# A change to a kernel

A Trainium2 kernel in raw Bass. Each change is traced through the code before it is run; then its result is given, and at the end why.

## The inputs

From the reference program:

~~~python
D_MODEL = 1024
BATCH = 1
SEQ = 1024
DEPTH = 2
CHUNK = 64
Q_BLOCK = 128
F32 = jnp.float32
HEAD_DIM = 64
N_HEADS_SB = 8
N_HEADS_FOX = 8
FORGET_BIAS = 3.0
N_HEADS_DSA = 16
DSA_LATENT = 192
DSA_ROPE = 64
DSA_KEY_DIM = DSA_ROPE + DSA_LATENT
DSA_V_HEAD = 64
IDX_HEADS = 16
IDX_DIM = 64
IDX_TOPK = 256
IDX_SCALE = (IDX_HEADS * IDX_DIM) ** -0.5
ROPE_THETA = 500000.0
D_FF = 2816
CONV_WIDTH = 3
LN_EPS = 1e-5
ALPHA = (2 * DEPTH) ** 0.25
BETA = (8 * DEPTH) ** -0.25
W_IN_AB = 3 * (N_HEADS_SB + N_HEADS_FOX) * HEAD_DIM + N_HEADS_FOX
W_IN_C = N_HEADS_DSA * DSA_KEY_DIM + DSA_ROPE + DSA_LATENT + IDX_HEADS * IDX_DIM + IDX_DIM + IDX_HEADS
kernel_name = 'hybrid_stickbreak_fox_dsa_convffn'
_drawn_inputs = setup_inputs
def setup_inputs(seed: int = 0) -> dict:
    key = jax.random.key(seed)
    ks = jax.random.split(key, 32)
    nrm = lambda k, shape, scale: jax.random.normal(k, shape, F32) * scale
    offsets = jax.random.randint(ks[1], (BATCH, 1), 0, 4096, dtype=jnp.int32)
    positions = (offsets + jnp.arange(SEQ, dtype=jnp.int32)[None, :]).astype(jnp.int32)
    inp = {'x': nrm(ks[0], (BATCH, SEQ, D_MODEL), 1.0), 'positions': positions}
    d_in = D_MODEL ** -0.5
    inp['l0_w_in'] = nrm(ks[2], (D_MODEL, W_IN_AB), d_in)
    inp['l0_b_f'] = FORGET_BIAS + nrm(ks[3], (N_HEADS_FOX,), 0.1)
    inp['l0_w_o'] = nrm(ks[4], (D_MODEL, D_MODEL), d_in * BETA)
    inp['l0_ln1_g'] = 1.0 + nrm(ks[5], (D_MODEL,), 0.02)
    inp['l0_ln1_b'] = nrm(ks[6], (D_MODEL,), 0.02)
    inp['l0_w_up'] = nrm(ks[7], (D_MODEL, 2 * D_FF), d_in)
    inp['l0_conv_w'] = nrm(ks[8], (CONV_WIDTH, D_FF), CONV_WIDTH ** -0.5)
    inp['l0_conv_b'] = nrm(ks[9], (D_FF,), 0.02)
    inp['l0_w_down'] = nrm(ks[10], (D_FF, D_MODEL), D_FF ** -0.5 * BETA)
    inp['l0_ln2_g'] = 1.0 + nrm(ks[11], (D_MODEL,), 0.02)
    inp['l0_ln2_b'] = nrm(ks[12], (D_MODEL,), 0.02)
    inp['l1_w_in'] = nrm(ks[13], (D_MODEL, W_IN_C), d_in)
    inp['l1_w_uv'] = nrm(ks[14], (N_HEADS_DSA, DSA_LATENT, DSA_V_HEAD), DSA_LATENT ** -0.5)
    inp['l1_w_o'] = nrm(ks[15], (N_HEADS_DSA * DSA_V_HEAD, D_MODEL), (N_HEADS_DSA * DSA_V_HEAD) ** -0.5 * BETA)
    inp['l1_ln1_g'] = 1.0 + nrm(ks[16], (D_MODEL,), 0.02)
    inp['l1_ln1_b'] = nrm(ks[17], (D_MODEL,), 0.02)
    inp['l1_w_up'] = nrm(ks[18], (D_MODEL, 2 * D_FF), d_in)
    inp['l1_conv_w'] = nrm(ks[19], (CONV_WIDTH, D_FF), CONV_WIDTH ** -0.5)
    inp['l1_conv_b'] = nrm(ks[20], (D_FF,), 0.02)
    inp['l1_w_down'] = nrm(ks[21], (D_FF, D_MODEL), D_FF ** -0.5 * BETA)
    inp['l1_ln2_g'] = 1.0 + nrm(ks[22], (D_MODEL,), 0.02)
    inp['l1_ln2_b'] = nrm(ks[23], (D_MODEL,), 0.02)
    return inp
def setup_inputs(seed=0):
    import zlib
    import numpy as np
    out = dict(_drawn_inputs(seed))
    spreads = {}
    factors = {'l0_b_f': 64.0,
     'l0_conv_b': 8.0,
     'l0_ln2_g': 2.688,
     'l1_ln1_g': 2.785,
     'l1_ln1_b': 2.782,
     'l1_conv_b': 8.0,
     'l1_ln2_g': 7.971,
     'l1_ln2_b': 8.211}
    for name, (base, spread) in spreads.items():
        noise = np.random.default_rng([zlib.crc32(name.encode()), seed]).standard_normal(out[name].shape)
        drawn = base * np.exp(spread * noise) if base else spread * noise
        out[name] = __import__('jax').numpy.asarray(drawn.astype(out[name].dtype))
    for name, factor in factors.items():
        out[name] = (out[name] * factor).astype(out[name].dtype)
    return out
~~~

## The kernel

This version passes the check below. Parts that the changes do not touch are left out, as marked.

~~~python
import numpy as np
from contextlib import ExitStack
import concourse.bass as bass
from concourse import mybir
F32 = mybir.dt.float32
BF16 = mybir.dt.bfloat16
I32 = mybir.dt.int32
ALU = mybir.AluOpType
ACT = mybir.ActivationFunctionType
AX = mybir.AxisListType
P = 128
D_MODEL = 1024
SEQ = 1024
DEPTH = 2
KT = D_MODEL // P
# ... lines 16 to 46 left out
TURN_LAG = {"sb": 3, "fox": 3}
# ... lines 48 to 57 left out
def trailing(pair, slot, kind, prev, lag, after_turn=None):
    def behind(k):
        return lag if after_turn is None else TURN_LAG[k] + after_turn
# ... lines 61 to 78 left out
        for slot, _ in pieces:
# ... lines 80 to 88 left out
        slot = self.slot(n)
        return self.base[slot] + i * self.per_iter[slot] + self.order[n]
    def used(self, n, i):
        slot = self.slot(n)
        return self.used_base[slot] + i * self.per_iter[slot] + self.order[n]
def program(nc, t_in, out):
    with ExitStack() as ctx:
        start = (nc.sbuf_base + 63) // 64 * 64
        KB = 1024
        limit = nc.sbuf_usable_end - start
        def sb(name, shape, dt, at):
            size = int(np.prod(shape[1:])) * (2 if dt == BF16 else 4)
            assert at + size <= limit, (name, at + size, limit)
            return nc.alloc_sbuf_tensor_at(name, shape, dt, offset=start + at)
        class Room:
            def __init__(self, at):
                self.at = at
            def __call__(self, name, shape, dt):
                t = sb(name, shape, dt, self.at)
# ... lines 108 to 125 left out
        assert keep.at <= 3 * KB
        wroom = Room(3 * KB)
# ... lines 128 to 135 left out
        arena = wroom.at
# ... lines 137 to 203 left out
            slot = feed.slot(n)
            pe.wait_ge(w_split[slot], feed.use(n, i) + 1)
            for k in range(k0, k1):
                wh = w_hi[slot][:, (k - k0) * P:(k - k0 + 1) * P]
                wl = w_lo[slot][:, (k - k0) * P:(k - k0 + 1) * P]
                for m, (w, a) in enumerate(((wh, act_hi), (wh, act_lo), (wl, act_hi))):
                    for h in range(2):
                        mm = pe.matmul(ps[:, bank + h, :], w, a[:, k, h * HALF:(h + 1) * HALF],
                                       start=(first and k == k0 and m == 0),
                                       stop=(last and k == k1 - 1 and m == 2))
            mm.then_inc(w_used[slot], 1)
        def row_product(pe, feed, n, bank, act_hi, act_lo, b, k, tiles):
            slot = feed.slot(n)
            rows = slice(b * P, (b + 1) * P)
            for m, (a, w) in enumerate(((act_hi, w_hi), (act_hi, w_lo), (act_lo, w_hi))):
                for h in range(2):
                    mm = pe.matmul(ps[:, bank + h, :], a[:, k, rows], w[slot][:, h * HALF:(h + 1) * HALF],
                                   start=(k == 0 and m == 0), stop=(k == tiles - 1 and m == 2))
            return mm
        def opening_product(pe, slot, slots, feed, act_hi, act_lo, tiles_ready, banks_read):
            if slot not in slots:
                return
            at, count = slots.index(slot), len(slots)
            for unit in range(2 * SLOTS * at // count, 2 * SLOTS * (at + 1) // count):
                n, j = unit // 2, unit % 2
                if unit == 0:
                    pe.wait_ge(*tiles_ready)
                    pe.wait_ge(*banks_read)
                if j == 0:
                    pe.wait_ge(w_split[feed.slot(n)], feed.use(n, 0) + 1)
                row_product(pe, feed, n, 2 * j, act_hi, act_lo, LATE_BLOCKS[j], n, KT)
        def product_part(pe, feed, n, h, ks):
            slot, bank = feed.slot(n), 2 * n
            for k in ks:
                wh, wl = w_hi[slot][:, k * P:(k + 1) * P], w_lo[slot][:, k * P:(k + 1) * P]
                for m, (w, a) in enumerate(((wh, xt_hi), (wh, xt_lo), (wl, xt_hi))):
                    mm = pe.matmul(ps[:, bank + h, :], w, a[:, k, h * HALF:(h + 1) * HALF],
                                   start=(k == 0 and m == 0), stop=(k == KT - 1 and m == 2))
            return mm
        def phase(sync, gpsimd, tensor, scalar, vector):
            return dict(sync=sync, gpsimd=gpsimd, tensor=tensor, scalar=scalar, vector=vector)
        def run_phases(*phases):
            with nc.Block() as block:
                @block.sync
                def _(sp):
                    for p in phases:
                        p["sync"](sp)
                @block.gpsimd
                def _(pool):
                    for p in phases:
                        p["gpsimd"](pool)
                @block.tensor
                def _(pe):
                    for p in phases:
                        p["tensor"](pe)
                @block.scalar
                def _(act):
                    for p in phases:
                        p["scalar"](act)
                @block.vector
                def _(dve):
                    for p in phases:
                        p["vector"](dve)
        room = Room(arena)
        xt_f = room("xt_f", [P, KT, SEQ], F32)
        wf_f = room("wf_f", [P, KT, 8], F32)
        wf_hi = room("wf_hi", [P, KT, 8], BF16)
        wf_lo = room("wf_lo", [P, KT, 8], BF16)
        gate_b = room("gate_b", [8, 1], F32)
        low = Room(res_at)
        cum_rows = low("cum_rows", [96, SEQ], BF16)
# ... lines 275 to 282 stand in the diff
        s_xt = [sem(f"xt_loaded{k}") for k in range(KT)]
        s_xh, s_xl = sem("xt_hi_written"), sem("xt_lo_written")
        s_const = sem("const_step")
        s_wfh, s_wfl = sem("wf_hi_written"), sem("wf_lo_written")
        s_tab, s_sin, s_tabst = sem("table_step"), sem("table_sin"), sem("table_stored")
        s_gmm, s_gact, s_gdve = sem("gate_product"), sem("gate_act"), sem("gate_dve")
        CONST_STEPS, GATE_STEPS, QK_COPIES = 9, 10, 6
        inv_2pi = float(np.float32(1 / (2 * np.pi)))
        pi_a = 6.28125
        rest = 2 * np.pi - pi_a
        pi_b = float(np.floor(rest * 2 ** 17) / 2 ** 17)
        pi_c = float(np.float32(rest - pi_b))
        magic = 1.5 * 2 ** 23
        pi_max = 3.1415925
        def start_sync(sp):
            sp.dma_start(xt_f[:, 0, :], t_in["xt"][:, 0, :]).then_inc(s_xt[0], 16)
            load_piece(sp, feed_qkv, 0, 0)
            for k in range(2, KT, 2):
                sp.dma_start(xt_f[:, k, :], t_in["xt"][:, k, :]).then_inc(s_xt[k], 16)
            for n in (1, 2):
                load_piece(sp, feed_qkv, n, 0)
        def start_scalar(act):
            act.dma_start(wf_f[:, :, :], t_in["l0_wf"]).then_inc(s_wf, 16)
            act.dma_start(gate_b[:, :], t_in["l0_bf"]).then_inc(s_wf, 16)
            for k in range(1, KT, 2):
                act.dma_start(xt_f[:, k, :], t_in["xt"][:, k, :]).then_inc(s_xt[k], 16)
            for k in range(KT):
                act.wait_ge(s_xt[k], 16)
                act.activation(xt_hi[:, k, :], xt_f[:, k, :], ACT.Copy).then_inc(s_xh, 1)
            act.preload_act_table_set("natural_log_exp_and_others")
            act.wait_ge(s_gmm, 1)
            act.wait_ge(s_wf, 32)
            act.activation(gate_x[:, :], banks(0)[0:8, :], ACT.Identity, bias=gate_b[:, 0:1]).then_inc(s_gact, 1)
            act.wait_ge(s_gact, 1)
            act.activation(gate_a[:, :], gate_x[:, :], ACT.Abs).then_inc(s_gact, 1)
            act.wait_ge(s_gact, 2)
            act.activation(gate_a[:, :], gate_a[:, :], ACT.Exp, scale=-1.0).then_inc(s_gact, 1)
            act.wait_ge(s_gact, 3)
            act.activation(gate_a[:, :], gate_a[:, :], ACT.Ln, bias=1.0).then_inc(s_gact, 1)
        def start_gpsimd(pool):
            steps = 0
            def done(ins):
                nonlocal steps
                steps += 1
                ins.then_inc(s_const, 1)
            done(pool.memset(ident[:, :], 0.0))
            done(pool.memset(ident_b[:, :], 0.0))
            done(pool.memset(mask_strict[:, :], 0.0))
            done(pool.memset(mask_causal[:, :], 0.0))
            done(pool.memset(ones[:, :], 1.0))
            pool.wait_ge(s_const, 5)
            for m in (ident, ident_b):
                done(pool.affine_select(out=m[:, :], in_=m[:, :], compare_op=ALU.not_equal, fill=1.0,
                                        base=0, pattern=[[-1, P]], channel_multiplier=1))
            done(pool.affine_select(out=mask_strict[:, :], in_=mask_strict[:, :], compare_op=ALU.is_gt,
                                    fill=MASKED, base=0, pattern=[[-1, P]], channel_multiplier=1))
            done(pool.affine_select(out=mask_causal[:, :], in_=mask_causal[:, :], compare_op=ALU.is_ge,
                                    fill=MASKED, base=0, pattern=[[-1, P]], channel_multiplier=1))
            pool.wait_ge(s_wf, 32)
            pool.tensor_copy(wf_hi[:, :, :], wf_f[:, :, :]).then_inc(s_wfh, 1)
            pool.wait_ge(s_wfh, 1)
            pool.tensor_tensor(wf_lo[:, :, :], wf_f[:, :, :], wf_hi[:, :, :], ALU.subtract).then_inc(s_wfl, 1)
            split_piece(pool, feed_qkv, 0, 0)
            split_piece(pool, feed_qkv, 1, 0)
            split_piece(pool, feed_qkv, 2, 0)
        def start_tensor(pe):
            pe.wait_ge(s_wfl, 1)
            for k in range(KT):
                pe.wait_ge(s_xl, k + 1)
                for h in range(2):
                    for m, (w, a) in enumerate(((wf_hi, xt_hi), (wf_hi, xt_lo), (wf_lo, xt_hi))):
                        mm = pe.matmul(ps[0:8, h, :], w[:, k, :], a[:, k, h * HALF:(h + 1) * HALF],
                                       start=(k == 0 and m == 0), stop=(k == KT - 1 and m == 2))
                if k == KT - 1:
                    mm.then_inc(s_gmm, 1)
                for e in range(2):
                    proj_half(pe, e, 0, [k])
        def start_vector(dve):
            for hh in range(2):
                other = slice((1 - hh) * HEAD_DIM, (2 - hh) * HEAD_DIM)
                dve.memset(q_ext[hh][other, :], -1.0 / SB_SCALE).then_inc(s_half, 1)
                dve.memset(k_ext[hh][other, :], 0.0).then_inc(s_half, 1)
            for k in range(KT):
                dve.wait_ge(s_xh, k + 1)
                dve.tensor_tensor(xt_lo[:, k, :], xt_f[:, k, :], xt_hi[:, k, :], ALU.subtract).then_inc(s_xl, 1)
            gstep = 0
            def gthen(ins):
                nonlocal gstep
# ... lines 371 to 385 stand in the diff
        stay = [low(f"stay{b}", [P, SEQ], F32) for b in range(2)]
        prob = [low(f"prob{b}", [P, SEQ], F32) for b in range(2)]
        assert low.at <= arena
        room = Room(arena)
        mix_hi = room("mix_hi", [P, KT, SEQ], BF16)
        mix_lo = room("mix_lo", [P, KT, SEQ], BF16)
        prob += [room(f"prob{b}", [P, SEQ], F32) for b in range(2, 4)]
        take += [room(f"take{b}", [P, SEQ], F32) for b in range(2, 4)]
        q_both, k_twice, q_ext, k_ext = [[room(f"{n}{hh}", [P, SEQ], BF16) for hh in range(2)]
                                         for n in ("q_both", "k_twice", "q_ext", "k_ext")]
        nq_hi, nq_lo, nk_hi, nk_lo = [room(n, [P, SEQ], BF16) for n in ("nq_hi", "nq_lo", "nk_hi", "nk_lo")]
        v_both = [room(f"v_both{hh}", [P, TB, P], BF16) for hh in range(2)]
        nv_hi, nv_lo = [room(n, [P, TB, P], BF16) for n in ("nv_hi", "nv_lo")]
        scratch = Room(xt_at)
        rope_rows = scratch("rope_rows", [P, 4], F32)
        pos_i = scratch("pos_i", [P, SEQ], I32)
        pos_f, angle, turns, rope_c, rope_s = [scratch(n, [P, SEQ], F32) for n in
            ("pos_f", "angle", "turns", "rope_c", "rope_s")]
        pt_hi = [room("pt_hi0", [P, TB, 512], BF16), room("pt_hi1", [P, TB // 2, 512], BF16)]
        pt_lo = [room("pt_lo0", [P, TB, 512], BF16), room("pt_lo1", [P, TB // 2, 512], BF16)]
        s_qk = sem("scores_ready")
        s_sfree = sem("score_bank_read")
        s_stay, s_sc, s_edge = [sem(n) for n in ("stay_ready", "suffix_ready", "edge_set")]
        s_mx, s_nm, s_ri = sem("max_ready"), sem("neg_max_ready"), sem("inverse_ready")
        s_wsb, s_wfox = sem("sb_weights_ready"), sem("fox_weights_ready")
        s_pv, s_oh, s_ol = sem("pv_ready"), sem("mix_hi_written"), sem("mix_lo_written")
        s_pj, s_pjh, s_pjl = sem("projected"), sem("proj_hi_written"), sem("proj_lo_written")
        s_cur, s_curv = [[sem(f"{n}_current{hh}") for hh in range(2)] for n in ("qk", "v")]
        s_cum, s_cumk = sem("cum_stored"), [sem(f"cum_current{hh}") for hh in range(2)]
        s_ot, s_os = sem("mix_part_copied"), sem("mix_summed")
        s_half = sem("halves_set")
        half_slots = [(0, 1), (2, 3, 4), (5, 6, 7), (8, 9), (10, 11, 12), (13, 14, 15)]
        def proj_bank(e, pair):
            return 2 + e if isinstance(pair, int) and pair == 0 else 4
        def proj_half(pe, e, pair, units):
            n, bank = e // 2, proj_bank(e, pair)
            first = isinstance(pair, int) and pair == 0
            for u in units:
                if u == 0:
                    if e % 2 == 0:
                        pe.wait_ge(w_split[n], feed_qkv.use(n, pair) + 1)
                    if not first:
                        pe.wait_ge(s_pjl, 6 * pair + e)
                if e < 4:
                    h = e % 2
                    wh, wl = w_hi[n][:, u * P:(u + 1) * P], w_lo[n][:, u * P:(u + 1) * P]
                    for m, (w, a) in enumerate(((wh, xt_hi), (wh, xt_lo), (wl, xt_hi))):
                        mm = pe.matmul(ps[:, bank, :], w, a[:, u, h * HALF:(h + 1) * HALF],
                                       start=(u == 0 and m == 0), stop=(u == KT - 1 and m == 2))
                else:
                    b = 4 * (e - 4) + u // 2
                    for k in range(u % 2 * 4, u % 2 * 4 + 4):
                        for m, (a, w) in enumerate(((xt_hi, w_hi), (xt_lo, w_hi), (xt_hi, w_lo))):
                            mm = pe.matmul(ps[:, bank, b % 4 * P:(b % 4 + 1) * P], a[:, k, b * P:(b + 1) * P],
                                           w[n][:, k * P:(k + 1) * P],
                                           start=(k == 0 and m == 0), stop=(k == KT - 1 and m == 2))
                if u == 7:
                    mm.then_inc(s_pj, 1)
        def opens_half(slot):
            return any(slots[0] == slot for slots in half_slots)
        def proj_slot(pe, slot, pair):
            for e, slots in enumerate(half_slots):
                if slot in slots:
                    at, of = slots.index(slot), len(slots)
                    proj_half(pe, e, pair, range((8 * at + of - 1) // of, (8 * at + 8 + of - 1) // of))
        def proj_ends(slot, pair, project, first):
            if slot == 0 and not first:
                return [(5, pair)]
            return [(e, pair + 1) for e, slots in enumerate(half_slots) if project and slots[-1] + 1 == slot]
        def proj_dst(e, pair):
            if e < 4:
                hi, lo = ((nq_hi, nq_lo), (nk_hi, nk_lo))[e // 2]
# ... lines 458 to 471 left out
        def proj_evac_lo(dve, e, pair):
            hi, lo, src = proj_dst(e, pair)
            dve.wait_ge(s_pjh, 6 * pair + e + 1)
            dve.tensor_tensor(lo, src, hi, ALU.subtract).then_inc(s_pjl, 1)
# ... lines 476 to 492 left out
        def load_cum(act, hh, pair):
            act.wait_ge(s_qk, STEPS * (pair - 1) + 8 * (hh + 1))
            at = (1 - hh) * HEAD_DIM
            act.dma_start(k_ext[hh][at:at + 3, :],
                          cum_dram[bass.ds(2 * (pair - N_SB // 2) + hh, 1)].rearrange("a r s -> (a r) s")
# ... lines 498 to 543 left out
        def group_in(slot, after_turn, pair, kind, prev):
            k, p, t = trailing(pair, slot, kind, prev, None, after_turn)
            if not k or group_end(t) is None:
                return None
            return p, 2 * (t // 8) + group_end(t)
        def pair_tensor(pe, pair, kind, prev, project):
            for slot in slots_of(kind, prev, 5):
                if kind:
# ... lines 552 to 558 left out
                    for c in range(0, n, 512):
# ... lines 560 to 564 left out
                                 (q_ext[hh][:, qs], k_ext[hh][:, c:c + w])]
                        for m, (a, b) in enumerate(parts):
                            mm = pe.matmul(bank[:, 0:w], a, b, start=(m == 0), stop=(m == 1 and not ends))
                        if ends:
                            mask = mask_strict if kind == "sb" else mask_causal
                            mm = pe.matmul(bank[:, w - P:w], ident_b[:, :], mask[:, :], start=False, stop=True)
                    mm.then_inc(s_qk, 1)
                    if project and not opens_half(slot):
                        proj_slot(pe, slot, pair + 1)
                for part, cuts in enumerate((((0, 3), (0, 1)), ((3, TB), (1, TB // 2)))):
                    found = group_in(slot, 2 + part, pair, kind, prev)
                    if not found:
                        continue
                    p, group = found
                    hh, g = group // 2, group % 2
                    if g == 0 and part == 0:
                        pe.wait_ge(s_curv[hh], 32 * (p + 1))
                    if part == 0:
                        pe.wait_ge(turning.lo, BATCHES * p + batches_through(4 * group + 3))
                        wait_if(pe, s_ol, 4 * p + group)
                    for j in range(*cuts[g]):
                        qs = max(0, j - 4) * P if g == 0 else j * P
                        ends = j == (TB, TB // 2)[g] - 1
                        for m, pt in enumerate((pt_hi, pt_lo)):
                            mm = pe.matmul(ps[:, 7, qs:512], v_both[hh][:, j, :], pt[g][:, j, qs:512],
                                           start=(j == 0 and m == 0), stop=(ends and m == 1), skip_group_check=True)
                    if part == 1:
                        mm.then_inc(s_pv, 1)
                if not kind:
                    opening_product(pe, slot, range(1, 8), feed_o0, mix_hi, mix_lo, (s_ol, 4 * (N_PAIRS - 1)),
                                    (s_sfree, STEPS * N_PAIRS))
                kind_then, p, t = trailing(pair, slot, kind, prev, None, 0)
                if prev is None and kind_then and t == 0:
                    pe.wait_ge(s_pjl, 6)
                if kind_then == "sb":
                    turning.turn(pe, p, t, s_wsb, STEPS * p + t + 1)
                elif kind_then == "fox":
                    turning.turn(pe, p, t, s_wfox, STEPS * (p - N_SB // 2) + t + 1)
                if kind and project and opens_half(slot):
                    proj_slot(pe, slot, pair + 1)
        def mix_views(group, pair):
            hh, g = group // 2, group % 2
            rows, other = slice(hh * 64, hh * 64 + 64), slice((1 - hh) * 64, (2 - hh) * 64)
            cols = slice((1 - g) * 512, (1 - g) * 512 + 512)
            return mix_hi[rows, pair, cols], mix_lo[rows, pair, cols], rows, other
        def pair_scalar(act, pair, kind, prev, project):
            if kind == "fox" and prev == "sb":
                act.preload_act_table_set("natural_log_exp_and_others")
            for slot in slots_of(kind, prev, 5):
                t, n = slot, (query_block(slot) + 1) * P
                for e, p in proj_ends(slot, pair, project, prev is None) if kind else ():
                    proj_evac_hi(act, e, p)
                turned, p, at = trailing(pair, slot, kind, prev, None, 1)
                if turned:
                    turning.write_hi(act, p, at)
                found = group_in(slot, 4, pair, kind, prev)
                if found:
                    p, group = found
                    _, _, rows, other = mix_views(group, p)
                    act.wait_ge(s_pv, 4 * p + group + 1)
                    act.activation(mix_t[rows, :], ps[other, 7, :], ACT.Copy).then_inc(s_ot, 1)
                found = group_in(slot, 5, pair, kind, prev)
                if found:
                    p, group = found
                    hi, _, rows, _ = mix_views(group, p)
                    act.wait_ge(s_os, 4 * p + group + 1)
                    act.activation(hi, ps[rows, 7, :], ACT.Copy).then_inc(s_oh, 1)
                if kind and prev:
                    if slot == 0:
                        make_current_qk(act, 1, pair)
                    elif slot == 1:
# ... lines 636 to 641 stand in the diff
                    load_cum(act, 1, pair)
                if project and slot == 11 and (kind == "fox" or isinstance(pair, int) and pair == N_SB // 2 - 1):
                    if kind == "sb":
                        act.wait_ge(s_cum, 48)
                    load_cum(act, 0, pair + 1)
                if kind == "sb":
                    scores = banks(2 * (t % 2))[:, 0:n]
                    act.wait_ge(s_qk, STEPS * pair + t + 1)
                    wait_if(act, s_sc, STEPS * pair + t - 1)
                    act.activation(stay[t % 2][:, 0:n], scores, ACT.Sigmoid, scale=-SB_SCALE).then_inc(s_stay, 1)
                    wait_if(act, s_wsb, STEPS * pair + t - 3)
                    act.activation(take[t % 4][:, 0:n], scores, ACT.Sigmoid, scale=SB_SCALE).then_inc(s_sfree, 1)
                if kind == "fox":
                    act.wait_ge(s_nm, STEPS * (pair - N_SB // 2) + t + 1)
                    act.wait_ge(turning.made, turning.prob_free(pair, t))
                    act.activation(prob[t % 4][:, 0:n], banks(2 * (t % 2))[:, 0:n], ACT.Exp, scale=SB_SCALE,
                                   bias=neg_max[:, t % 4:t % 4 + 1],
                                   accum_out=row_sum[:, t % 4:t % 4 + 1]).then_inc(s_sfree, 1)
        def pair_vector(dve, pair, kind, prev, project):
            own = pair - N_SB // 2
            for slot in slots_of(kind, prev, 5):
                t, n = slot, (query_block(slot) + 1) * P
                for e, p in proj_ends(slot, pair, project, prev is None) if kind else ():
                    proj_evac_lo(dve, e, p)
                if kind == "fox":
                    dve.wait_ge(s_qk, STEPS * pair + t + 1)
                    dve.tensor_reduce(row_max[:, t % 4:t % 4 + 1], banks(2 * (t % 2))[:, 0:n], AX.X,
                                      ALU.max).then_inc(s_mx, 1)
                    dve.wait_ge(s_mx, STEPS * own + t + 1)
                    dve.tensor_scalar(neg_max[:, t % 4:t % 4 + 1], row_max[:, t % 4:t % 4 + 1], -SB_SCALE, None,
                                      ALU.mult).then_inc(s_nm, 1)
                turned, p, at = trailing(pair, slot, kind, prev, None, 1)
                if turned:
                    turning.write_lo(dve, p, at)
                found = group_in(slot, 4, pair, kind, prev)
                if found:
                    p, group = found
                    _, _, rows, _ = mix_views(group, p)
                    dve.wait_ge(s_ot, 4 * p + group + 1)
                    dve.tensor_tensor(ps[rows, 7, :], ps[rows, 7, :], mix_t[rows, :], ALU.add).then_inc(s_os, 1)
                found = group_in(slot, 5, pair, kind, prev)
                if found:
                    p, group = found
                    hi, lo, rows, _ = mix_views(group, p)
                    dve.wait_ge(s_oh, 4 * p + group + 1)
                    dve.tensor_tensor(lo, ps[rows, 7, :], hi, ALU.subtract).then_inc(s_ol, 1)
                kind1, p1, t1 = trailing(pair, slot, kind, prev, 1)
                n1 = (query_block(t1) + 1) * P
                if kind1 == "fox":
                    dve.wait_ge(s_sfree, STEPS * p1 + t1 + 1)
                    wait_if(dve, s_wfox, STEPS * (p1 - N_SB // 2) + t1 - 3)
                    dve.reciprocal(row_inv[:, t1 % 4:t1 % 4 + 1], row_sum[:, t1 % 4:t1 % 4 + 1]).then_inc(s_ri, 1)
                if kind1 == "sb":
                    dve.wait_ge(s_stay, STEPS * p1 + t1 + 1)
                    wait_if(dve, turning.made, turning.prob_free(p1, t1))
                    dve.tensor_tensor_scan(prob[t1 % 4][:, n1 - 2::-1], stay[t1 % 2][:, n1 - 1:0:-1],
                                           ones[:, 0:1].to_broadcast([P, n1 - 1]), 1.0, ALU.mult,
                                           ALU.mult).then_inc(s_sc, 1)
        def split_qkv_hi(pool, n, pair):
            pool.wait_ge(w_loaded[n], 16 * (feed_qkv.use(n, pair) + 1))
            pool.wait_ge(s_pj, 6 * (pair - 1) + 2 * (n + 1))
            pool.tensor_tensor(w_hi[n][:, :], w_stage[n][:, :], ones[:, 0:1].to_broadcast([P, KT * P]),
                               ALU.mult).then_inc(w_cast[n], 1)
        def split_qkv_lo(pool, n, pair):
            pool.wait_ge(w_cast[n], feed_qkv.use(n, pair) + 1)
            pool.tensor_tensor(w_lo[n][:, :], w_stage[n][:, :], w_hi[n][:, :], ALU.subtract).then_inc(w_split[n], 1)
        def pair_gpsimd_sb(pool, pair):
            for t in range(STEPS):
                n = (query_block(t) + 1) * P
                pool.wait_ge(s_sfree, STEPS * pair + t + 1)
                pool.wait_ge(s_sc, STEPS * pair + t + 1)
                pool.tensor_tensor(prob[t % 4][:, 0:n], take[t % 4][:, 0:n], prob[t % 4][:, 0:n],
# ... lines 714 to 730 left out
        def all_pairs(eng, each):
            first_fox = N_SB // 2
            each(eng, 0, "sb", None, True)
            with eng.Fori(1, first_fox - 1) as pair:
                each(eng, pair, "sb", "sb", True)
            each(eng, first_fox - 1, "sb", "sb", True)
            each(eng, first_fox, "fox", "sb", True)
# ... lines 738 to 740 left out
            each(eng, N_PAIRS, None, "fox", False)
        def rotary_angles(dve, t):
            def then(ins, step):
                ins.then_inc(s_tab, 1)
                dve.wait_ge(s_tab, 11 * t + step)
            if t == 0:
                dve.wait_ge(s_pos, 32)
                then(dve.tensor_copy(pos_f[:, :], pos_i[:, :]), 1)
            else:
                then(dve.tensor_copy(tiny[:, 0:1], rope_rows[:, 0:1]), 1)
            then(dve.tensor_scalar(angle[:, :], pos_f[:, :], rope_rows[:, 2 * t:2 * t + 1], None, ALU.mult), 2)
            then(dve.tensor_scalar(turns[:, :], angle[:, :], inv_2pi, magic, ALU.mult, ALU.add), 3)
            then(dve.tensor_scalar(turns[:, :], turns[:, :], -magic, None, ALU.add), 4)
            for n, c in enumerate((pi_a, pi_b, pi_c)):
                then(dve.scalar_tensor_tensor(angle[:, :], turns[:, :], -c, angle[:, :], ALU.mult, ALU.add), 5 + n)
            then(dve.tensor_scalar(angle[:, :], angle[:, :], pi_max, -pi_max, ALU.min, ALU.max), 8)
        def rotary_sines(act, t):
            act.wait_ge(s_tab, 11 * t + 8)
            if t:
                act.wait_ge(s_tabst, 32)
            act.activation(rope_s[:, :], angle[:, :], ACT.Sin).then_inc(s_sin, 1)
            act.activation(rope_c[:, :], angle[:, :], ACT.Sin, scale=0.5).then_inc(s_sin, 1)
        def rotary_finish(dve, t):
            dve.wait_ge(s_sin, 2 * t + 2)
            dve.tensor_tensor(rope_c[:, :], rope_c[:, :], rope_c[:, :], ALU.mult).then_inc(s_tab, 1)
            dve.wait_ge(s_tab, 11 * t + 9)
            dve.tensor_scalar(rope_c[:, :], rope_c[:, :], -2.0, 1.0, ALU.mult, ALU.add).then_inc(s_tab, 1)
            dve.tensor_scalar(rope_s[:, :], rope_s[:, :], rope_rows[:, 2 * t + 1:2 * t + 2], None,
                              ALU.mult).then_inc(s_tab, 1)
        def rotary_store(act, t):
            act.wait_ge(s_tab, 11 * t + 11)
            for c, tab in enumerate((rope_c, rope_s)):
                act.dma_start(tables[2 * t + c], tab[:, :]).then_inc(s_tabst, 16)
        def heads_sync(sp):
            load_rest(sp, feed_qkv)
            load_first(sp, feed_o0)
        def heads_gpsimd(pool):
            for n in range(2):
                split_qkv_hi(pool, n, 1)
                split_qkv_lo(pool, n, 1)
            pool.wait_ge(s_edge, 4)
            with pool.Fori(0, N_SB // 2) as pair:
                pair_gpsimd_sb(pool, pair)
            def splits_ahead(pair):
                def splits(t):
                    if t == 2:
                        split_qkv_hi(pool, 2, pair + 1)
                    elif t == 3:
                        split_qkv_lo(pool, 2, pair + 1)
                    elif t in (6, 11):
                        split_qkv_hi(pool, t // 11, pair + 2)
                    elif t in (7, 12):
                        split_qkv_lo(pool, t // 12, pair + 2)
                return splits
            def splits_last(t):
                if t == 2:
                    split_qkv_hi(pool, 2, N_PAIRS - 1)
                elif t == 3:
                    split_qkv_lo(pool, 2, N_PAIRS - 1)
                elif t == 7:
                    split_first(pool, feed_o0, (3,))
            def splits_o(t):
                if t == 1:
                    pool.wait_ge(s_pj, 6 * N_PAIRS)
                if t in (1, 3, 5):
                    split_first(pool, feed_o0, (t // 2,))
            with pool.Fori(N_SB // 2, N_PAIRS - 2) as pair:
                pair_gpsimd_fox(pool, pair, splits_ahead(pair))
            pair_gpsimd_fox(pool, N_PAIRS - 2, splits_last)
            pair_gpsimd_fox(pool, N_PAIRS - 1, splits_o)
        def heads_tensor(pe):
# ... lines 812 to 818 stand in the diff
        def heads_scalar(act):
            act.preload_act_table_set("sigmoid_and_others")
            for e in range(4):
                proj_evac_hi(act, e, 0)
            for hh in range(2):
                make_current_qk(act, hh, 0)
            for e in range(4, 6):
# ... lines 826 to 837 stand in the diff
            dve.wait_ge(s_edge, 4)
            all_pairs(dve, pair_vector)
        def rotary_sync(sp):
            sp.dma_start(pos_i[:, :], t_in["positions"]).then_inc(s_pos, 16)
            sp.dma_start(rope_rows[:, :], t_in["rope_rows"]).then_inc(s_pos, 16)
        def rotary_scalar(act):
            for t in range(2):
                rotary_sines(act, t)
                rotary_store(act, t)
            act.wait_ge(s_tabst, 64)
        def rotary_vector(dve):
            for t in range(2):
                rotary_angles(dve, t)
                rotary_finish(dve, t)
        opening = phase(start_sync, start_gpsimd, start_tensor, start_scalar, start_vector)
        heads = phase(heads_sync, heads_gpsimd, heads_tensor, heads_scalar, heads_vector)
        s_gb, s_blk, s_acc = sem("gb_loaded"), sem("block_done"), sem("accumulated")
        s_st, s_mv, s_ve, s_sd, s_rs = [sem(n) for n in ("stats", "moments", "variance", "deviation", "rstd")]
        s_g, s_b = sem("scaled"), sem("shifted")
        s_nt, s_nh, s_nl = sem("norm_transposed"), sem("norm_hi"), sem("norm_lo")
        def phases_done(tag):
            return ("o0", "dn0", "o1", "dn1").index(tag)
        PLAIN = 2
        SUMMED = FT - 2 * PLAIN
        s_nf, s_xst = sem("norm_f32_written"), sem("residual_stored")
        s_cw, s_cv, s_ge, s_hm, s_hh, s_hl = [sem(n) for n in
            ("conv_w", "conv_step", "gelu", "hidden", "hidden_hi", "hidden_lo")]
        s_ts, s_th, s_tl = sem("token_sum"), sem("token_sum_hi"), sem("token_sum_lo")
        s_wh, s_wlo, s_ws = sem("operand_hi"), sem("operand_lo"), sem("strip_sum")
        s_pu, s_p1, s_cb = sem("half_product"), sem("first_copied"), sem("combined")
        def up_products_done(layer):
            return dict(products=(s_pu, 5 * SUMMED * (layer + 1)))
        def back_and_norm(tag, feed, tiles, act_hi, act_lo, names, free_at, bank_of, next_feed, early, load_x=None,
                          final=None, after=None, started=None, rotary=False, layer=0, spill=None):
            room = Room(free_at)
            ln_stats = room(f"ln_stats_{tag}", [P, TB, 2 * 6], F32)
            g_rows = room(f"g_rows_{tag}", [P, D_MODEL], F32)
            b_rows = room(f"b_rows_{tag}", [P, D_MODEL], F32)
            s_x = [sem(f"{tag}_x_loaded{g}") for g in range(2)] if load_x is not None else None
            at = phases_done(tag)
            s_out = sem(f"{tag}_stored") if final is not None else None
            tail = tiles - SLOTS
            def block_done(eng, g, j):
                n = g * tiles + tiles - 1
                if j < GROUP - 1:
                    eng.wait_ge(s_blk, 2 * (GROUP - 1) * at + (GROUP - 1) * g + j + 1)
                else:
                    eng.wait_ge(w_used[feed.slot(n)], feed.used(n, 0) + 1)
            def turn_banks(i):
                if i < GROUP:
                    bank = bank_of[1 if i == 2 else 0]
                    return bank, bank + 1
                return (bank_of[0], bank_of[1]) if i % 2 == 0 else (bank_of[2], bank_of[3])
            def turned_views(i):
                lo_bank, hi_bank = turn_banks(i)
                cols = slice(BLOCKS[i] * P, (BLOCKS[i] + 1) * P)
                for h, bank in enumerate((lo_bank, hi_bank)):
                    ks = slice(4 * h, 4 * h + 4)
                    yield xt_hi[:, ks, cols], xt_lo[:, ks, cols], ps[:, bank, :].rearrange("p (k n) -> p k n", k=4)
            def sync_program(sp):
                if started:
                    sp.wait_ge(*started)
                for n in range(SLOTS, 2 * SLOTS):
                    load_piece(sp, feed, n, 0)
                    if after and n == SLOTS:
                        sp.wait_ge(*after["products"])
                    if load_x is not None:
                        b = BLOCKS[n - SLOTS]
                        sp.dma_start(x_res[:, b, :], load_x[:, b, :]).then_inc(s_x[0], 16)
                if after:
                    sp.wait_ge(s_hl, FT * (layer + 1))
# ... lines 909 to 912 left out
                for n in range(2 * SLOTS, 2 * tiles):
                    load_piece(sp, feed, n, 0)
                    if load_x is not None and n < 3 * SLOTS:
                        b = BLOCKS[n - SLOTS]
                        sp.dma_start(x_res[:, b, :], load_x[:, b, :]).then_inc(s_x[1], 16)
                if next_feed is not None:
# ... lines 919 to 921 left out
                if final is not None:
# ... lines 923 to 926 left out
            def gpsimd_program(pool):
                split_rest(pool, feed)
                if next_feed is not None:
# ... lines 930 to 1002 left out
            def scalar_program(act):
# ... lines 1004 to 1007 left out
                def highs(i):
                    act.wait_ge(s_nt, TB * at + i + 1)
                    b = BLOCKS[i]
                    for h, (hi, _, src) in enumerate(turned_views(i)):
                        act.activation(hi, src, ACT.Copy).then_inc(s_nh, 1)
                        if spill is not None:
                            act.activation(xt_f32[:, 4 * h:4 * h + 4, b * P:(b + 1) * P], src,
                                           ACT.Copy).then_inc(s_nf, 1)
                    if spill is not None:
# ... lines 1017 to 1035 left out
            def vector_program(dve):
                def accumulate(i):
                    g, j, b = i // GROUP, i % GROUP, BLOCKS[i]
                    block_done(dve, g, j)
                    if load_x is not None:
# ... lines 1041 to 1063 left out
                def lows(i):
                    for h, (hi, lo, src) in enumerate(turned_views(i)):
                        dve.wait_ge(s_nh, 2 * TB * at + 2 * i + h + 1)
                        if spill is not None:
# ... lines 1068 to 1097 left out
        hroom = Room(arena)
# ... lines 1099 to 1103 left out
        xt_f32 = sb("xt_f32", [P, KT, SEQ], F32, hid_lo_at + (FT - 2 * KT) * SEQ * 2)
# ... lines 1105 to 1110 left out
        assert side.at <= res_at + 32 * KB
        x_spilled = [nc.dram_tensor(f"x_spilled{n}", (P, TB, D_MODEL), F32, kind="Internal").ap() for n in range(2)]
        room = Room(after_hid)
# ... lines 1114 to 1117 left out
        conv_w = [sb(f"conv_w_up{n}", [P, FT * 4], F32, 2560) for n in range(2)]
# ... lines 1119 to 1417 left out
        layer0 = [
            opening, heads,
            back_and_norm("o0", feed_o0, KT, mix_hi, mix_lo, (t_in["l0_ln1_g"], t_in["l0_ln1_b"]),
                          arena + 32 * KB, (0, 2, 4, 6), feed_up0, early_strips(feed_up0), load_x=t_in["x"], spill=x_spilled[0],
# ... lines 1422 to 1429 left out
        room = Room(arena)
# ... lines 1431 to 1630 left out
        room = Room(after_score)
        q_now_at = (limit - 16 * KB) // 32 * 32
# ... lines 1633 to 1826 left out
        room = Room(arena + 8 * KB + (sum(span) * 2 + 31) // 32 * 32)
        prob7 = [room(f"prob7_{b}", [P, SEQ], F32) for b in range(4)]
        assert room.at <= val_at
        room = Room(after_qs)
# ... lines 1831 to 1858 left out
        def latent_tensor(pe, pair, kind, prev):
            for slot in lat_slots(kind):
# ... lines 1861 to 1877 left out
                if t is not None:
# ... lines 1879 to 1902 left out
                if t is not None:
                    if prev is None and t == 0:
# ... lines 1905 to 1912 left out
        def latent_scalar(act, pair, kind, prev):
            for slot in lat_slots(kind):
                p, t = steps_behind(act, pair, slot, kind, prev, SUMS_LAG + 1)
                if t is not None:
# ... lines 1917 to 1927 left out
                if t is not None:
# ... lines 1929 to 1934 left out
        def latent_vector(dve, pair, kind, prev):
            for slot in lat_slots(kind):
                p, t = steps_behind(dve, pair, slot, kind, prev, SUMS_LAG + 1)
                if t is not None:
# ... lines 1939 to 1955 left out
                if t is not None and t % 4 == 3:
# ... lines 1957 to 2012 left out
        run_phases(
# ... lines 2014 to 2017 left out
            back_and_norm("o1", feed_o1, KT, xt_hi, xt_lo, (t_in["l1_ln1_g"], t_in["l1_ln1_b"]),
                          arena, (0, 2, 4, 6), feed_up1, early_strips(feed_up1), started=(s_upl, 2 * N_PAIRS), layer=1, spill=x_spilled[1]),
# ... lines 2020 to 2092 left out
~~~

## The check

Each version is built for the chip and then run in the instruction-level simulator with its race detector on. The run must end, and the outputs must be finite and agree with the reference within bounds. A version can fail by a data race, a semaphore race, a deadlock, NaN or inf, wrong values, a read of memory that it has not written, or a refusal by the build. The simulator fills memory that was never written with NaN and refuses most reads of bytes that still belong to an earlier tile. The race detector takes semaphore waits and drains, with what follows from them, as order. Queue order serves between TensorE's matmuls and transposes, except in the row-tile case below; on another engine it does not order a compute instruction's write after an earlier compute instruction's read, whatever the distance. It also counts as data races, when nothing orders them, two engines on one PSUM bank and 32-partition quadrant, reads included; two matmuls from different row tiles of one tiling mode into one bank and quadrant; and two Pool instructions in which different Q7 cores both read or both write the same 16 partitions, the cores being counted from each operand's start partition. A wait on an engine's compute instruction covers its earlier compute instructions. Most reads of SBUF or PSUM bytes last written under another tensor's name are refused, padding included.

## Change 1, to the kernel above

~~~diff
--- before.py
+++ after.py
@@ -275,8 +275,8 @@
         gate_x = room("gate_x", [8, SEQ], F32)
         gate_a = room("gate_a", [8, SEQ], F32)
         gate_m = room("gate_m", [8, SEQ], F32)
-        gate_c = room("gate_c", [8, SEQ], F32)
-        gate_p = room("gate_p", [8, SEQ], BF16)
+        gate_c = sb("gate_c", [8, SEQ], F32, arena - 4 * KB)
+        gate_p = sb("gate_p", [8, SEQ], BF16, arena + 30 * KB)
         tables = nc.dram_tensor("rope_tables", (4, P, SEQ), F32, kind="Internal").ap()
         cum_dram = nc.dram_tensor("cum_rows", (N_FOX, 3, SEQ), BF16, kind="Internal").ap()
         s_pos, s_wf = sem("pos_loaded"), sem("wf_loaded")
@@ -371,15 +371,19 @@
                 gstep += 1
                 ins.then_inc(s_gdve, 1)
                 dve.wait_ge(s_gdve, gstep)
+            dve.wait_ge(s_xl, KT)
             dve.wait_ge(s_gact, 1)
             gthen(dve.tensor_scalar(gate_m[:, :], gate_x[:, :], 0.0, None, ALU.min))
             dve.wait_ge(s_gact, 4)
             gthen(dve.tensor_tensor_scan(gate_c[:, :], gate_m[:, :], gate_a[:, :], 0.0, ALU.add, ALU.subtract))
+            for e in range(2):
+                proj_evac_lo(dve, e, 0)
             for r in range(3):
                 gthen(dve.tensor_copy(gate_p[:, :], gate_c[:, :]))
                 gthen(dve.tensor_copy(cum_rows[32 * r:32 * r + 8, :], gate_p[:, :]))
                 if r < 2:
                     gthen(dve.tensor_tensor(gate_c[:, :], gate_c[:, :], gate_p[:, :], ALU.subtract))
+                    proj_evac_lo(dve, 2 + r, 0)
         low = Room(res_at + 2 * KB)
         mix_t = low("mix_t", [P, 512], F32)
         take = [low(f"take{b}", [P, SEQ], F32) for b in range(2)]
@@ -636,6 +640,10 @@
                         make_current_v(act, 0, pair)
                     elif slot == 6:
                         make_current_v(act, 1, pair)
+                if prev is None and slot == 8:
+                    act.wait_ge(s_gdve, GATE_STEPS)
+                    for r in range(3):
+                        act.dma_start(cum_dram[:, r, :], cum_rows[32 * r:32 * r + 8, :]).then_inc(s_cum, 16)
                 if project and slot == 11:
                     make_current_qk(act, 0, pair + 1)
                 if kind == "fox" and slot == 0:
@@ -812,7 +820,6 @@
             for e in range(2, 6):
                 proj_half(pe, e, 0, range(8))
             pe.wait_ge(s_gact, 1)
-            pe.wait_ge(s_gdve, GATE_STEPS)
             pe.wait_ge(s_const, CONST_STEPS)
             pe.wait_ge(s_half, 4)
             all_pairs(pe, pair_tensor)
@@ -826,12 +833,9 @@
                 proj_evac_hi(act, e, 0)
             for hh in range(2):
                 make_current_v(act, hh, 0)
-            act.wait_ge(s_gdve, GATE_STEPS)
-            for r in range(3):
-                act.dma_start(cum_dram[:, r, :], cum_rows[32 * r:32 * r + 8, :]).then_inc(s_cum, 16)
             all_pairs(act, pair_scalar)
         def heads_vector(dve):
-            for e in range(6):
+            for e in range(4, 6):
                 proj_evac_lo(dve, e, 0)
             for b in range(4):
                 dve.memset(prob[b][:, P - 1:SEQ:P], 0.0).then_inc(s_edge, 1)
~~~

### Trace

1. The hunks in order.
 - Buffers: `gate_c` moves to `arena - 4 * KB` and `gate_p` to `arena + 30 * KB`.
 - `start_vector`: adds `dve.wait_ge(s_xl, KT)`. `proj_evac_lo` for e = 0, 1 goes after the scan, and for e = 2, 3 inside the r loop.
 - `pair_scalar`: at slot 8 of the call with `prev is None`, the s_gdve wait and the three cum DMAs are issued.
 - `heads_tensor`: loses `pe.wait_ge(s_gdve, GATE_STEPS)`.
 - `heads_scalar`: loses the s_gdve wait and the three DMAs.
 - `heads_vector`: evacuates only e = 4, 5.

2. Bytes of `gate_p`. `xt_f` is [P, 8, 1024] F32, 32 KiB from arena, so k = 7 lies at 28 to 32 KiB. `gate_p` is 2 KiB at 30 to 32 KiB, which is the second half of xt_f[0:8, 7, :]. Can its first write meet a pending access of xt_f? The DMA into k = 7 is waited on by ACT (`act.wait_ge(s_xt[k], 16)`). ACT's read increments s_xh to 8, and DVE waits for s_xh 8. DVE's own read of xt_f for xt_lo increments s_xl to 8, and queue order would not order a later write after it. The new `dve.wait_ge(s_xl, KT)` supplies that order.

3. Later owners of those bytes. In the heads map `mix_hi` holds 0 to 16 KiB and `mix_lo` 16 to 32 KiB, so 30 to 32 KiB is mix_lo[:, 7, :]. It is written only for p = 7, by DVE itself, after every gate step has been waited on through gthen. The four groups cover both row halves and both column halves, so the later product reads bytes written under mix_lo. There is no conflict.

4. Bytes of `gate_c`. `low` restarts at res_at + 2 KiB: mix_t 2, take 8, stay 8, prob 8, ending at res_at + 28 KiB, with `assert low.at <= arena`. cum_rows holds the first 2 KiB. The lines that place res_at are left out. If the residual of 32 KiB is the last thing before arena, as the bound `res_at + 32 * KB` elsewhere suggests, then gate_c takes exactly the free 28 to 32 KiB. Even an overlap with prob[1] would meet DVE's memset after the waited gate chain. gate_c is written by the scan before any read, and x_res loads belong to the o0 phase, whose feed needs Pool splits in pair 7, after `s_pj` 48. The printed lines show no meeting.

5. The gate buffers that stay. wf_f, wf_hi, wf_lo and gate_b take about 544 bytes, so gate_x is near 32.5 to 36.5 KiB, gate_a to 40.5 and gate_m to 44.5. The heads map has prob[2] at 32 to 36, prob[3] at 36 to 40, take[2] at 40 to 44 and take[3] at 44 to 48, then q_both from 48. The old gate_c ended past 48 KiB and the old gate_p lay on q_both. The new places no longer touch q_both, which matters because s_pjl 4 now comes before the last gate_p write.

6. With ACT's s_gdve wait gone, can ACT write take[2] over gate_m or the tail of gate_a while DVE still reads them? At t = 2 of pair 0 the code has `wait_if(act, s_sc, STEPS * pair + t - 1)`, which is s_sc >= 1. DVE's first scan increments it, after start_vector and the memsets. gthen has waited for the read of gate_m by then, and a wait on a compute instruction covers the engine's earlier compute instructions. At t = 3 the value is 2. take[0], take[1] and stay lie in low, clear of every gate buffer.

7. prob[2] and prob[3] are first written by the DVE memsets. Column 127 of prob[2] is bytes 508 to 511, the end of wf_lo, which PE reads. DVE waited for s_gact 4, and ACT reached it after s_gmm 1, the last gate product. Reads of gate_x and gate_a by ACT are under s_gact 2 and 4, and DVE's reads are under gthen. In the sb pairs, Pool's writes to prob wait for s_sc.

8. The removed PE wait. Did it protect PSUM? The gate product sits in banks 0 and 1, and ACT reads it for gate_x. `pe.wait_ge(s_gact, 1)` stays and covers that read. Banks 2 to 7 are the projections, with proj_bank = 2 + e. In the old order DVE evacuated them after GATE_STEPS, so the removed wait never covered those reads. What does is s_cur through make_current (lines left out) and `pe.wait_ge(s_pjl, 6)`. Nothing is lost here.

9. Moved evacuations: is there a cycle? DVE's e = 0 waits for s_pjh 1. ACT finishes Ln (s_gact 4) and goes to `proj_evac_hi` for e = 0 to 3, which needs s_pj 1 to 4. PE gives 1 and 2 in start_tensor and 3 to 6 in heads_tensor before any removed or kept wait; those need w_split from Pool's start phase and s_xl, which DVE issued earlier. DVE then passes e = 0, 1, then r = 0 with e = 2, and r = 1 with e = 3. Only after that does ACT's make_current_qk need s_pjl up to 4 at most from these, and e = 4, 5 follow on both engines. No engine waits on something behind itself.

10. PSUM collisions in the moved code: `proj_evac_lo` waits for s_pjh e + 1, so ACT has left bank 2 + e, and PE has closed that bank before s_pj. While DVE reads bank 2, PE writes banks 4 to 7. s_pjl still rises in the order e = 0 to 5, so for the evacuations of these banks its thresholds mean the same.

11. Gate steps: min 1, scan 2, r = 0 makes 3, 4, 5, r = 1 makes 6, 7, 8, r = 2 makes 9, 10. GATE_STEPS = 10 matches. The evacuations increment s_pjl only, so gthen's exact waits stay right. The subtract takes gate_c and gate_p both from partition 0, so it is not the two-quadrant case that the Trainium skill warns of on its VectorE page.

12. The cum DMAs at slot 8. all_pairs passes prev None only for pair 0; the final call has prev "fox". So three DMAs are issued once, outside a Fori, and s_cum reaches 48. Does the first use wait? load_cum in pair N_SB // 2 - 1, slot 11, has `act.wait_ge(s_cum, 48)`, and that pair comes after pair 0's slot 8 on ACT. The s_gdve wait of 10 was met before DVE entered all_pairs, so ACT cannot stick. cum_rows at res_at to res_at + 2 KiB is under no low buffer, so the DMA reads intact rows.

13. Names: proj_evac_lo is defined after start_vector but is called only when run_phases runs, as proj_half already is in start_tensor. Both new offsets lie below the limit.

14. Weighing: no fault was found. The riskiest new access is ACT's write of take[2] over gate_m without the s_gdve wait, closed by `wait_if(act, s_sc, STEPS * pair + t - 1)`. Next is gate_p over xt_f, closed by `dve.wait_ge(s_xl, KT)`. What remains uncertain is the unseen placement below arena and the unseen make_current lines. The forecast is a pass.

Verdict before the run: it passes the check (chance of passing: 88 in 100).

### Result

The version passed the check.

## Why change 1 passed

A near version failed with a data race:

~~~text
RaceCondition: Single-core race (core 0)
WRITE(q_both0_101) without proper synchronization with prior op READ(gate_c_86) which is DVE instruction #25, but this WRITE is only synchronized with DVE instructions through #24. The current op is SDMA packets on HWDGE queue of Activation (qActDynamicHW) engines 0,1,2,3,4,5,6,7,8,9,10,11,12,13,14,15 (#6 on engine 0).
Prior Instruction I-20124 : DVE TensorCopy out=[dt.bfloat16@gate_p_87_set:[[1024, 8], [1, 1024]]] in=[dt.float32@gate_c_86_set:[[1024, 8], [1, 1024]]]  update:S[gate_dve]++1
[cut]
~~~

From that version to this one:

~~~diff
--- before.py
+++ after.py
@@ -276,6 +276,6 @@
         gate_a = room("gate_a", [8, SEQ], F32)
         gate_m = room("gate_m", [8, SEQ], F32)
-        gate_c = room("gate_c", [8, SEQ], F32)
-        gate_p = room("gate_p", [8, SEQ], BF16)
+        gate_c = sb("gate_c", [8, SEQ], F32, arena - 4 * KB)
+        gate_p = sb("gate_p", [8, SEQ], BF16, arena + 30 * KB)
         tables = nc.dram_tensor("rope_tables", (4, P, SEQ), F32, kind="Internal").ap()
         cum_dram = nc.dram_tensor("cum_rows", (N_FOX, 3, SEQ), BF16, kind="Internal").ap()
@@ -372,4 +372,5 @@
                 ins.then_inc(s_gdve, 1)
                 dve.wait_ge(s_gdve, gstep)
+            dve.wait_ge(s_xl, KT)
             dve.wait_ge(s_gact, 1)
             gthen(dve.tensor_scalar(gate_m[:, :], gate_x[:, :], 0.0, None, ALU.min))
~~~

The change issues the `proj_evac_lo` calls for e = 0 to 3 between gate steps, so `s_pjl` can reach 4 before the gate chain ends. Before the change, `heads_vector` ran all six after the chain, so any `s_pjl` count also covered the gate reads.

That makes the old places of the gate buffers dangerous. After `gate_m` (about 40.5 to 44.5 KiB past `arena`), `gate_c` would end near 48.5 KiB, while `q_both0` starts at 48 KiB.

The near version shows it. Counting DVE instructions in `start_vector`: 4 memsets, 8 `xt_lo` subtractions, min and scan (14), e = 0 and 1 (16), r = 0 with e = 2 (20), r = 1 with e = 3 (24). Number 25 is the r = 2 copy from `gate_c`. The message says that the write of `q_both0` is ordered only through #24, which fits a wait on `s_pjl` 4; the `make_current_qk` lines are left out, so that wait is likely.

Here `gate_c` sits at `arena - 4 * KB` and `gate_p` at `arena + 30 * KB`, away from `q_both`. `gate_p` now covers the second half of `xt_f[0:8, 7, :]`, and `dve.wait_ge(s_xl, KT)` orders its first write after DVE's own reads. Off TensorE, queue order does not order a compute instruction's write after an earlier compute instruction's read, but the waits in `gthen` on the min and the scan already come before that write, and a wait on a compute instruction covers the engine's earlier compute instructions. By the printed code the added wait is therefore redundant; a version without it is not run.

On a chip. No chip run of this version is shown, and a pass in the simulator leaves that open.

The trace in hindsight. The forecast was right. Step 5 decided it: it put the old `gate_c` end past 48 KiB on `q_both` and noted that `s_pjl` 4 comes before the last `gate_p` write, which is the instruction the near version's message names. Step 2 was right that the new place of `gate_p` is safe. Steps 2 and 14 are wrong to rest this on `dve.wait_ge(s_xl, KT)` alone: the `gthen` waits on the min and the scan, which come before the first `gate_p` write, already cover DVE's reads of `xt_f`.

Step 10 is false in "While DVE reads bank 2, PE writes banks 4 to 7": nothing printed orders e = 1's last matmuls before that read, so bank 3 is possible too. It is still another bank.

Steps 4, 8 and 9 leaned on left-out lines: where `res_at` lies below `arena`, and what `make_current_qk` waits for. The pass shows that this checker found no fault in the placement, though not where `res_at` lies; the message supports the second.

To carry over. When instructions whose semaphore also stood for the end of an earlier chain are moved into that chain, check each buffer of the chain against the later tensors at its bytes, and each new place for a wait that covers its previous readers.
